# A change to a kernel

A Trainium2 kernel in raw Bass. Each change is traced through the code before it is run; then its result is given, and at the end why.

## The inputs

From the reference program:

~~~python
D_MODEL = 1024
BATCH = 1
SEQ = 1024
DEPTH = 1
D_MIX = D_MODEL
SSM_WIDTH = D_MIX // 2
SSM_GROUP = 16
SSM_GROUPS = SSM_WIDTH // SSM_GROUP
SSM_STATE = 64
MLA_HEADS = 4
QK_NOPE = 128
QK_ROPE = 64
QK_DIM = QK_NOPE + QK_ROPE
V_HEAD = 128
MLA_WIDTH = MLA_HEADS * V_HEAD
Q_LORA = 256
KV_LORA = 128
PLE_DIM = 256
ROPE_THETA = 10000.0
Q_BLOCK = 128
LN_EPS = 1e-5
RMS_EPS = 1e-6
DT_MIN = 1e-3
DT_MAX = 1e-1
MAX_POS_OFFSET = 4096
DEEPNORM_ALPHA = (2 * DEPTH) ** 0.25
DEEPNORM_BETA = (8 * DEPTH) ** -0.25
IN_SPLITS = (SSM_WIDTH, SSM_WIDTH, Q_LORA, KV_LORA, QK_ROPE, MLA_WIDTH)
D_IN = sum(IN_SPLITS)
IN_SPLIT_POINTS = tuple(int(v) for v in np.cumsum(IN_SPLITS)[:-1])
GRID_W = 64
HEAD_DIM = 64
N_HEADS_DIL = 8
N_HEADS_NA = 8
WIDTH_DIL = N_HEADS_DIL * HEAD_DIM
WIDTH_NA = N_HEADS_NA * HEAD_DIM
DIL_PATTERNS = ((128, 1), (512, 4), (2048, 16))
QUERY_BLOCK = 64
NA_ROWS_MAX = 8
NA_COLS = 16
T5_BUCKETS = 32
T5_MAX_DISTANCE = 1024
D_FF = 2816
CONV_WIDTH = 3
def setup_inputs(seed=0):
    out = dict(first_inputs(seed))
    for name, value in second_inputs(seed + 1).items():
        if name != "x":
            out[name + "_2"] = value
    return out
def setup_inputs(seed=0):
    import zlib
    import numpy as np
    out = dict(_drawn_inputs(seed))
    spreads = {}
    factors = {'a_re': 64.0,
     'a_im': 64.0,
     'log_dt': 64.0,
     'b_re': 64.0,
     'b_im': 64.0,
     'c_re': 64.0,
     'c_im': 64.0,
     'b_glu': 8.0,
     'q_norm_g': 8.0,
     'kv_norm_g': 8.0,
     'g_mix_2': 8.0,
     'g_ffn_2': 3.758,
     'conv_b_2': 8.0,
     'g_final_2': 2.704}
    for name, (base, spread) in spreads.items():
        noise = np.random.default_rng([zlib.crc32(name.encode()), seed]).standard_normal(out[name].shape)
        drawn = base * np.exp(spread * noise) if base else spread * noise
        out[name] = __import__('jax').numpy.asarray(drawn.astype(out[name].dtype))
    for name, factor in factors.items():
        out[name] = (out[name] * factor).astype(out[name].dtype)
    return out
~~~

## The kernel

This version passes the check below. Parts that the changes do not touch are left out, as marked.

~~~python
import math
from contextlib import ExitStack
import numpy as np
import concourse.bass as bass
from concourse import mybir
F32 = mybir.dt.float32
I32 = mybir.dt.int32
F32R = mybir.dt.float32r
ALU = mybir.AluOpType
ACT = mybir.ActivationFunctionType
P = 128
SEQ = 1024
D = 1024
FT = D // P
BANK = 512
# ... lines 16 to 24 left out
CHUNKS = SEQ // STEP
# ... lines 26 to 37 left out
for _name, _n in (("ln_emb_g", 8), ("ln_emb_b", 8), ("b_glu", 4), ("q_norm_g", 2), ("kv_norm_g", 1),
                  ("ln_g", 8), ("ln_b", 8), ("c", 8), ("b_ada", 48), ("g_mix", 8), ("g_ffn", 8),
                  ("conv_w", 3 * 2 * N_UP), ("conv_b", 2 * N_UP), ("g_final", 8)):
# ... lines 41 to 53 stand in the diff
        def cols(a, b, parts=P):
            if b <= FRONT * PAGE:
                return front[0:parts, a:b]
            return back[0:parts, a - FRONT * PAGE:b - FRONT * PAGE]
        def rounded_pages(name, a, n):
            return [nc.alloc_sbuf_tensor_at(f"{name}_{k}", [P, PAGE], F32R, offset=pages_at + at * PAGE * 4)[:, :]
                    for k, at in enumerate(range(a, a + n) if isinstance(a, int) else a)]
# ... lines 61 to 63 left out
        def page(a, n=1, off=0):
            return cols(a * PAGE + off, (a + n) * PAGE + off)
        def pages(a, n):
            return page(a, n).rearrange("p (k t) -> p k t", k=n)
        def two(b):
            return ps[:, b:b + 2, :].rearrange("p a b -> p (a b)")
# ... lines 70 to 90 left out
        ring = pages(0, RING)
        XN = pages(4, FT)
        XS = pages(12, 4)
        SS = page(12, 4).rearrange("p (i q n) -> p i q n", i=2, q=PAIRS)
        YF = pages(12, 4)
        GS = pages(16, 4)
        WB = page(20, 4).rearrange("p (i q n) -> p i q n", i=2, q=PAIRS)
        CQ = pages(20, 2)
# ... lines 99 to 101 left out
        GM = pages(24, 4)
# ... lines 103 to 108 left out
        _e0 = 40 * PAGE + 2 * PAIRS * 144
        EE = cols(_e0, _e0 + 2 * PAIRS * CHUNKS).rearrange("p (i q n) -> p i q n", i=2, q=PAIRS)
# ... lines 111 to 125 stand in the diff
        V2 = page(24, 4).rearrange("p (k d) -> p k d", k=8)
        OAT = pages(28, 4)
        DQ, DK, DVT = pages(28, 4), pages(24, 4), pages(38, 4)
# ... lines 129 to 132 left out
        QN2, ONT = pages(12, 4), pages(16, 4)
# ... lines 134 to 139 left out
        VTR = pages(16, 4)
        MRG, GT = pages(20, FT), pages(38, 2)
        U2_G, P1_G, U3_G, S2_G = (cols(40 * PAGE + BANK * k, 40 * PAGE + BANK * (k + 1)) for k in range(4))
        ACTV, UPB, UPC = pages(20, 6), pages(38, 2), pages(18, 2)
# ... lines 144 to 148 left out
        HV, HV2, H4 = pages(24, FT), pages(20, FT), pages(16, 4)
        X3, X4 = pages(12, FT), pages(4, FT)
        H_ALL = [nc.alloc_sbuf_tensor_at(n, [P, FT * PAGE], F32R, offset=pages_at + a * PAGE * 4)[:, :]
                 .rearrange("p (k t) -> p k t", k=FT) for n, a in (("h_high", 4), ("h_low", 42))]
        HH, HL = ([x[:, k, :] for k in range(FT)] for x in H_ALL)
        WR = rounded_pages("w_parts", 34, 4)
        WR_LAST = rounded_pages("w_parts_last", 42, 2)
        WR_1 = rounded_pages("w_parts_1", 36, 4)
        MH, ML = rounded_pages("mix_high", (15, 46, 48, 49, 42, 43, 44, 45), 8), \
            rounded_pages("mix_low", (16, 17, 18, 19, 24, 25, 26, 27), 8)
        UH, UL = rounded_pages("u_high", (12, 13, 14, 20, 21, 22, 23, 40), 8), \
            rounded_pages("u_low", (16, 17, 18, 19, 24, 25, 26, 27), 8)
        WR_PG = rounded_pages("w_parts_pg", (48, 49), 2)
        def w_parts_1(b):
            m = (b - B_WPG) // 2
            if m == 2:
# ... lines 165 to 169 left out
        GATE_FIRST = rounded_pages("gate_first", 20, 2)
        AR = rounded_pages("ffn_parts", (32, 33, 40, 41, 12, 13, 14, 15), 8)
        WR_UP = rounded_pages("up_parts", (16, 17, 34, 36, 35, 37), 6)
# ... lines 173 to 185 left out
        WR_OUT = rounded_pages("out_parts", (34, 36, 35, 37, 32, 33), 6)
# ... lines 187 to 229 left out
        def attention_pe(pe, A, bufs, items, per_turn, turns, before):
# ... lines 231 to 276 left out
        def attention_dve(dve, A, bufs, items, per_turn, turns, scale, before):
            SBUF, PTB = bufs
            n, step, used = len(items), 0, 0
            for what in steps_of(items, per_turn, turns):
# ... lines 281 to 306 left out
                if 0 <= j < n:
# ... lines 308 to 314 left out
                    dve.tensor_copy(PTB[j % 2][:, 0:h], two(4)[:, 0:h]).then_inc(S(f"{A}_pt_dve"), 1)
# ... lines 316 to 322 left out
        def attention_act(act, A, bufs, items, scale):
            SBUF, PTB = bufs
            n = len(items)
            for i in range(n + LAG):
# ... lines 327 to 335 left out
                if 0 <= j < n:
                    w = items[j][2]
                    if w > P:
# ... lines 339 to 342 left out
                        act.activation(PTB[j % 2][:, BANK:BANK + h], two(4)[:, BANK:BANK + h], ACT.Copy)\
# ... lines 344 to 347 left out
        BUFS_1 = ([page(20), page(22), page(21)], [page(47), page(23)])
        PT_IN = [BUFS_1[0][2], BUFS_1[0][0]]
        BUFS_2 = ([page(32), page(33), page(34)], [page(35), page(36)])
        def mla_items():
            items = []
            for h in range(MLA_HEADS):
# ... lines 354 to 364 stand in the diff
            turns = [(OBUF[h % 2], GM[:, h, :], GM[:, h, :]) for h in range(MLA_HEADS)]
            return items, 8, turns
# ... lines 367 to 374 left out
        def dl_pe(pe):
            for u in range(DL_UNITS + DL_OUT):
                if u < DL_UNITS:
# ... lines 378 to 381 left out
                    for i in range(2):
                        h = slice(64 * i, 64 * i + 64)
# ... lines 384 to 456 left out
        def dl_act(act):
            for u in range(DL_UNITS + DL_OUT):
# ... lines 459 to 473 left out
                if o >= 0 and o % 4 == 3:
                    hp, half = divmod(o // 4, 2)
# ... lines 476 to 496 left out
        def na_pe(pe):
            for u in range(NA_UNITS + OUT_LAG):
                if u < NA_UNITS:
                    hp, m, c0, n = na_unit(u)
# ... lines 501 to 520 left out
                if 0 <= o < NA_UNITS:
                    hp, m, c0, n = na_unit(o)
# ... lines 523 to 533 left out
        def na_dve(dve):
            for u in range(NA_UNITS + OUT_LAG):
                if u < NA_UNITS:
                    hp, m, c0, n = na_unit(u)
# ... lines 538 to 561 left out
        def na_act(act):
            for u in range(NA_UNITS + OUT_LAG):
# ... lines 564 to 583 left out
                if o >= 0 and o % 4 == 3:
                    hp, half = divmod(o // 4, 2)
# ... lines 586 to 610 left out
        def tiles_to(N, k):
            names = list(NORMS)
            return sum(NORMS[x] for x in names[:names.index(N)]) + k
# ... lines 614 to 630 left out
        def norm_pe(pe, N, kts, src, ones_, centered, T, ready=None, parts=FT):
            if centered:
# ... lines 633 to 637 left out
                spread_tiles(pe, T[2][:, 0:256]).then_inc(S("norm_mean_spread"), 1)
            for k in range(kts):
                pe.wait_ge(S("norm_square"), tiles_to(N, k + 1))
                sum_tiles(pe, 2, ones_, T[k % 2], k == 0, k == kts - 1).then_inc(S("norm_square_used"), 1)
            pe.wait_ge(S("norm_rstd"), norms_to(N))
            spread_tiles(pe, T[2][:, 256:512]).then_inc(S("norm_spread"), 1)
# ... lines 644 to 649 left out
        def square_act(act, N, k, src, T):
# ... lines 651 to 654 left out
            act.activation(T[k % 2], src(k), ACT.Square).then_inc(S("norm_square"), 1)
        def square_dve(dve, N, k, T):
# ... lines 657 to 661 left out
            dve.tensor_tensor(T[2], T[0] if k == 1 else T[2], T[k % 2], ALU.add).then_inc(S("tile_added"), 1)
        def sum_pe(pe, N, T):
            pe.wait_ge(S("tile_added"), added_to(N, ADDED[N] - 1))
            sum_tiles(pe, 0, ones[:], T[2], True, False)
            for k in range(ADDED[N], FT):
                pe.wait_ge(S("norm_square"), squares_to(N, k + 1))
                sum_tiles(pe, 0, ones[:], T[k % 2], False, k == FT - 1).then_inc(S("norm_square_used"), 1)
            pe.wait_ge(S("norm_rstd"), norms_to(N))
            spread_tiles(pe, T[2][:, 256:512]).then_inc(S("norm_spread"), 1)
# ... lines 671 to 716 left out
        def final_scale_dve(dve, h, k):
            dve.wait_ge(S("norm_spread"), norms_to("final") + h)
            x = half_of(X4[:, k, :], h).rearrange("p (j t) -> p j t", j=2)
            dve.scalar_tensor_tensor(x, x, V("g_final", k), FINAL_SPREAD[h], ALU.mult, ALU.mult)\
                .then_inc(S("norm_ready"), 1)
# ... lines 722 to 725 left out
        def squares_act(act, N, kts, src, epscol, centered, T):
            for k in range(kts):
                if centered:
                    act.wait_ge(S("norm_centred"), centred_to(N, k + 1))
                if k >= 2:
                    act.wait_ge(S("norm_square_used"), tiles_to(N, k - 1))
                act.activation(T[k % 2], src(k), ACT.Square).then_inc(S("norm_square"), 1)
            act.wait_ge(S("norm_square_used"), tiles_to(N, kts))
            act.activation(T[2][:, 256:512], ps[:, 2, 0:256], ACT.Sqrt, bias=eps[:, epscol:epscol + 1])\
                .then_inc(S("norm_std"), 1)
        def norm_act(act, N, kts, src, dst, gain, bias, epscol, centered, T):
            squares_act(act, N, kts, src, epscol, centered, T)
            for k in range(kts):
                act.wait_ge(S("norm_scaled"), tiles_to(N, k + 1))
                if bias is None:
                    act.activation(dst(k), dst(k), ACT.Copy, scale=gain(k)).then_inc(S("norm_ready"), 1)
                else:
                    act.activation(dst(k), dst(k), ACT.Identity, scale=gain(k), bias=bias(k))\
                        .then_inc(S("norm_ready"), 1)
# ... lines 745 to 748 left out
        def rstd_dve(dve, N, kts, src, centered, T, between=None):
            if centered:
                dve.wait_ge(S("norm_mean"), centred_to(N, FT) // FT)
                dve.tensor_copy(T[2][:, 0:256], ps[:, 0, 0:256]).then_inc(S("norm_stat_read"), 1)
# ... lines 753 to 759 left out
            dve.reciprocal(T[2][:, 256:512], T[2][:, 256:512]).then_inc(S("norm_rstd"), 1)
# ... lines 761 to 779 left out
        def latent_sums_pe(pe, i):
            pe.wait_ge(S("norm_square"), tiles_to("kv_norm", i + 1))
            ones_ = ones_q if i else ones_kv
            sum_tiles(pe, 7, ones_[:], TEMPS_2[i % 2], i < 2, i != 1).then_inc(S("norm_square_used"), 1)
        def latent_spread_pe(pe, N):
            pe.wait_ge(S("norm_rstd"), norms_to(N))
            if N == "q_norm":
                pe.wait_ge(S("norm_scaled"), tiles_to("kv_norm", 1))
            else:
                pe.wait_ge(S("z_free"), 16)
# ... lines 790 to 793 left out
        def latent_square_act(act, i):
            if i == 2:
                act.wait_ge(S("norm_square_used"), tiles_to("kv_norm", 1))
            act.activation(TEMPS_2[i % 2], latent(i)[0], ACT.Square).then_inc(S("norm_square"), 1)
        def latent_root_act(act, N, i):
            act.wait_ge(S("norm_square_used"), tiles_to("kv_norm", i + 1))
# ... lines 800 to 802 left out
        def latent_gain_act(act, i):
            x, _, gain = latent(i)
            act.wait_ge(S("norm_scaled"), tiles_to("kv_norm", i + 1))
            act.activation(x, x, ACT.Copy, scale=gain).then_inc(S("norm_ready"), 1)
# ... lines 807 to 915 left out
        def _(sp):
# ... lines 917 to 938 left out
            def slot_free(b):
# ... lines 940 to 942 left out
                if KINDS[o - B_WOUT] == "summed":
                    X = UP if o >= B_UP else OUT if o >= B_WOUT2 else GATES
                    n, half = divmod(o - X.base, 2)
# ... lines 946 to 995 left out
            def gates_out(n):
                sp.wait_ge(S("block_act"), GATES.act["s", 2 * n + 1] if n < FIRST else GATES.act["v", n])
                for half in range(2):
                    sp.dma_start(gate_spill[2 * n + half], GT[:, half, :]).then_inc(S("gates_out"), 16)
# ... lines 1000 to 1042 left out
            for h in range(2):
                for k in range(FT):
                    sp.wait_ge(S("norm_ready"), tiles_to("final", 8 * h + k + 1))
# ... lines 1046 to 1054 left out
        def _(pool):
# ... lines 1056 to 1088 left out
            pool.wait_ge(S("norm_ready"), tiles_to("q_norm", 2))
            for half in range(2):
                pool.dma_start(page(46)[64 * half:64 * half + 64, :], KR[0:64, :]).then_inc(S("kr_landed"), 16)
                pool.dma_start(page(47)[64 * half:64 * half + 64, :], KR[64:128, :]).then_inc(S("kr_landed"), 16)
            pool.wait_ge(S("dve_step"), DVE_STEP["cm_zero"])
            pool.dma_start(CM[:, SEQ - P:SEQ], t["causal"]).then_inc(S("cm_landed"), 16)
# ... lines 1095 to 1103 left out
            for k in range(4):
                pool.tensor_tensor(MH[k], GS[:, k, :], zero[:, 0:1].to_broadcast((P, PAGE)), ALU.add)\
                    .then_inc(S("pool_step"), 1)
                pool.wait_ge(S("pool_step"), POOL_STEP["zero"] + k + 1)
                pool.tensor_tensor(ML[k], GS[:, k, :], MH[k].bitcast(F32), ALU.subtract).then_inc(S("gs_split"), 1)
# ... lines 1109 to 1114 stand in the diff
                pool.wait_ge(S(f"w_landed{b % RING}"), i * (16 * per // RING) + 16 * (b // RING + 1))
                if (n >= 2 or per) and b < B_DOWN:
# ... lines 1117 to 1147 left out
                pool.tensor_tensor(low, raw, high.bitcast(F32), ALU.subtract).then_inc(S("w_split"), 1)
# ... lines 1149 to 1168 left out
                else:
                    split(B_WPG + x)
# ... lines 1171 to 1177 stand in the diff
            split_stage(B_V1, 4, 1)
            for j in range(8):
# ... lines 1180 to 1190 left out
            def gate_first(u):
                at, n = slice((u - 22) % 4 * 256, (u - 22) % 4 * 256 + 256), nth(B_MERGE)
# ... lines 1193 to 1196 left out
                if u < 26:
                    ins = pool.tensor_tensor(GATE_FIRST[0][:, at], raw, zero[:, 0:1].to_broadcast((P, 256)), ALU.add)
                else:
                    pool.wait_ge(S("w_high"), n + 1)
                    ins = pool.tensor_tensor(GATE_FIRST[1][:, at], raw, GATE_FIRST[0][:, at].bitcast(F32), ALU.subtract)
# ... lines 1202 to 1205 left out
            def split_sums(X, free):
                split0 = parts_before(X)
                for s, (n, p) in enumerate(X.order):
# ... lines 1209 to 1213 left out
                    if p == 1:
# ... lines 1215 to 1217 left out
                        pool.tensor_tensor(a11, a11, a21, ALU.subtract).then_inc(S("block_sum"), 1)
                    if p == (2 if X is OUT else 1):
# ... lines 1220 to 1224 left out
                        pool.tensor_tensor(s2, a22, a11, ALU.subtract).then_inc(S("block_sum"), 1)
# ... lines 1226 to 1237 left out
        def _(act):
            act.dma_start(small[:, 0:3 * PAIRS], t["ssm"][:, 0:3 * PAIRS]).then_inc(S("vec_landed"), 16)
            act.dma_start(vec[:], t["vec"]).then_inc(S("vec_landed"), 16)
            for h in range(4):
                act.dma_start(XN[:, 2 * h:2 * h + 2, :], t["xT"].rearrange("(k p) t -> p k t", p=P)
# ... lines 1243 to 1255 left out
            act.activation(sm(8), sm(5), ACT.Sin, scale=0.5).then_inc(S("act_step"), 1)
            act.wait_ge(S("eps_set"), 2)
# ... lines 1258 to 1263 stand in the diff
                if tile < 4:
                    dst = dst.rearrange("p (s n) -> p n s", s=STEP)
                    src = src.rearrange("p (n s) -> p n s", s=STEP)
                act.activation(dst, src, func).then_inc(S("z_free"), 1)
# ... lines 1268 to 1272 left out
            act.wait_ge(S("z_free"), 4)
# ... lines 1274 to 1301 left out
            act.activation(SIN, COS, ACT.Sin).then_inc(S("act_step"), 1)
            act.activation(page(47), COS, ACT.Sin, scale=0.5).then_inc(S("act_step"), 1)
            for x in range(24, 32):
# ... lines 1305 to 1314 left out
                    latent_root_act(act, "q_norm", 2)
                if x == 28:
# ... lines 1317 to 1337 stand in the diff
                    .then_inc(S("glu_sig"), 1)
            act.activation(na_sum[:, 0:1], eps[:, 0:1], ACT.Exp)
# ... lines 1340 to 1346 stand in the diff
            for m in range(8):
                act.wait_ge(S("u_ready"), m + 1)
                act.activation(UH[m], XN[:, m, :], ACT.Copy).then_inc(S("u_high"), 1)
            ada_read(16, 8)
            def pg_high(m):
                b = B_WPG + 2 * m
                act.wait_ge(S(f"w_landed{b % RING}"), 16 * (b // RING + 1))
                act.wait_ge(S("w_used"), B_WOUT + whole(b) - (2 if m < 5 else 1))
# ... lines 1355 to 1361 stand in the diff
            ada_read(24, 8)
            act.activation(stat[:, 0:1], eps[:, 0:1], ACT.Sqrt)
# ... lines 1364 to 1369 left out
            def biased(k):
                act.wait_ge(S("norm_scaled"), scaled_to(("z", k)))
                act.activation(HV[:, k, :], X2[:, k, :], ACT.Identity, bias=V("ln_b", k)).then_inc(S("norm_ready"), 1)
# ... lines 1373 to 1385 left out
            def mixed_high(k):
                act.wait_ge(S("norm_scaled"), scaled_to(("m", k)))
                act.activation(HH[k], X2[:, k, :], ACT.Identity, scale=gains[:, k:k + 1], bias=ada[:, k:k + 1])\
                    .then_inc(S("norm_ready"), 1)
# ... lines 1390 to 1420 left out
            for j in range(2):
                act.wait_ge(S("dil_v_tiles"), j + 1)
                act.activation(DVT[:, j, :], two(2 * j), ACT.Copy).then_inc(S("dil_v_act"), 1)
# ... lines 1424 to 1449 left out
            def partial(X, n, p, dst, before):
                act.wait_ge(S("tile_done"), X.done(n, p))
                if before:
                    act.wait_ge(S("block_dve"), before)
                act.activation(dst, ps[:, up_bank(n), :], ACT.Copy).then_inc(S("block_act"), 1)
            def gate_whole(i):
# ... lines 1456 to 1458 left out
                act.activation(GT[:, i % 2, :], two(2 * i), ACT.Sigmoid).then_inc(S("block_act"), 1)
# ... lines 1460 to 1549 left out
            for k in range(FT):
                act.wait_ge(S("norm_scaled"), tiles_to("rms_ffn", k + 1))
                act.activation(HH[k], HV2[:, k, :], ACT.Identity, scale=gains[:, 8 + k:9 + k], bias=ada[:, 24 + k:25 + k])\
                    .then_inc(S("h_high"), 1)
            for k in range(FT):
                act.activation(HV2[:, k, :], HV2[:, k, :], ACT.Identity, scale=gains[:, 8 + k:9 + k],
                               bias=ada[:, 24 + k:25 + k]).then_inc(S("norm_ready"), 1)
# ... lines 1557 to 1568 left out
            def centre(n, half, src):
                if n > 0:
                    act.wait_ge(S("ffn_ready"), n)
                act.activation(UPB[:, half, :], src, ACT.Identity, scale=one(conv, n + (2 + half) * N_UP),
                               bias=one(conv, n + (6 + half) * N_UP)).then_inc(S("block_act"), 1)
# ... lines 1574 to 1588 left out
            for half in range(2):
                act.wait_ge(S("tile_done"), UP_TILE + half + 1)
# ... lines 1591 to 1663 left out
        def _(dve):
            chain = [0]
            def link(ins):
                chain[0] += 1
                ins.then_inc(S("dve_chain"), 1)
                dve.wait_ge(S("dve_chain"), chain[0])
            def tt(o, a, b, op):
                link(dve.tensor_tensor(o, a, b, op))
# ... lines 1672 to 1693 left out
            dve.sem_inc(S("ones_set"), 1)
# ... lines 1695 to 1699 left out
            dve.sem_inc(S("dve_step"), 1)
# ... lines 1701 to 1755 left out
            dve.sem_inc(S("dve_step"), 1)
# ... lines 1757 to 1769 left out
            dve.sem_inc(S("dve_step"), 1)
# ... lines 1771 to 1784 left out
            dve.sem_inc(S("dve_step"), 1)
# ... lines 1786 to 1792 left out
            dve.sem_inc(S("dve_step"), 1)
# ... lines 1794 to 1810 left out
            n1 = slice(0, CHUNKS - 1)
# ... lines 1812 to 1814 left out
            tt(S0[:, :, 1:], T2[:, :, n1], S0[:, :, 1:], ALU.subtract)
            tt(T2[:, :, n1], S1[:, :, n1], E0[:, :, n1], ALU.mult)
            tt(S1[:, :, 1:], T2[:, :, n1], T1[:, :, n1], ALU.add)
            link(dve.memset(S0[:, :, 0:1], 0.0))
            link(dve.memset(S1[:, :, 0:1], 0.0))
            dve.sem_inc(S("dve_step"), 1)
            pos_i = page(47).bitcast(I32)
            dve.wait_ge(S("pos_landed"), 16)
            link(dve.tensor_copy(COS, pos_i))
            dve.wait_ge(S("consts_landed"), 64)
            link(dve.tensor_scalar(COS, COS, rope_c[:, 0:1], None, ALU.mult))
            reduce_angle(COS, SIN)
            dve.sem_inc(S("dve_step"), 1)
            dve.wait_ge(S("act_step"), ACT_STEP["rope_sin"])
            link(dve.tensor_scalar(SIN, SIN, rope_c[:, 1:2], None, ALU.mult))
            tt(COS, page(47), page(47), ALU.mult)
            link(dve.tensor_scalar(COS, COS, -2.0, 1.0, ALU.mult, ALU.add))
            latent_dve(dve, "kv_norm", (0,))
            latent_dve(dve, "q_norm", (1, 2))
# ... lines 1834 to 1858 stand in the diff
                                       GS[:, m, :].rearrange("p (n s) -> p s n", s=STEP),
                                       page(20 + m % 2).rearrange("p (s n) -> p s n", s=STEP), ALU.mult))
                dve.sem_inc(S("glu_used"), 1)
# ... lines 1862 to 1870 left out
            attention_dve(dve, "mla", BUFS_1, *mla_items(), MLA_SCALE, last_gated)
# ... lines 1872 to 1879 stand in the diff
                dve.wait_ge(S("u_high"), k + 1)
                dve.tensor_tensor(UL[k], XN[:, k, :], UH[k].bitcast(F32), ALU.subtract).then_inc(S("u_split"), 1)
            link(dve.scalar_tensor_tensor(small[:, 272:280], VV("ln_g"), 1.0 / D, VV("ln_g"), ALU.mult, ALU.mult))
            link(dve.scalar_tensor_tensor(small[:, 280:288], VV("ln_g"), 1.0 / D, VV("ln_b"), ALU.mult, ALU.mult))
            tt(B_SQUARE, VV("ln_b"), VV("ln_b"), ALU.mult)
            for weights, x in ((SUM_G2, small[:, 272:280]), (SUM_GB, small[:, 280:288])):
                link(dve.tensor_copy(weights, x.unsqueeze(2).to_broadcast((P, FT, 32))))
            for i in range(2):
                for j in range(4):
# ... lines 1889 to 1891 left out
                    dve.tensor_tensor(X2[:, m, :], XN[:, m, :], X2[:, m, :], ALU.add)\
# ... lines 1893 to 1899 left out
            def modulation_1():
# ... lines 1901 to 1903 left out
                dve.sem_inc(S("gains_made"), 1)
# ... lines 1905 to 1917 left out
            def mean_square():
                dve.wait_ge(S("norm_square_used"), tiles_to("rms_mix", FT))
# ... lines 1920 to 1922 left out
                dve.sem_inc(S("mean_square"), 1)
# ... lines 1924 to 1934 left out
            def mixed_norm(k):
                dve.wait_ge(S("norm_stat_read"), 4)
                dve.wait_ge(S("norm_ready"), y_ready(k))
                dve.tensor_tensor(X2[:, k, :], HV[:, k, :], RSTD_MIX, ALU.mult).then_inc(S("norm_scaled"), 1)
            def low_mix(k):
                dve.wait_ge(S("h_high"), k + 1)
                dve.tensor_tensor(HL[k], H4[:, k % 4, :], HH[k].bitcast(F32), ALU.subtract).then_inc(S("h_split"), 1)
# ... lines 1942 to 1955 left out
            for j in range(2, 4):
                dve.wait_ge(S("dil_v_tiles"), j + 1)
                dve.tensor_copy(DVT[:, j, :], two(2 * j)).then_inc(S("dil_v_dve"), 1)
# ... lines 1959 to 1973 left out
            dve.sem_inc(S("gains_made"), 1)
# ... lines 1975 to 1978 left out
            def sum_4(X, n):
# ... lines 1980 to 1982 left out
                dve.tensor_tensor(a12, a12, s2, ALU.subtract).then_inc(S("block_dve"), 1)
# ... lines 1984 to 1997 left out
            def branch_low(k):
                dve.wait_ge(S("h_high"), H_BRANCH + k + 1)
                dve.tensor_tensor(BL[k], OAT[:, k, :] if k < 4 else ONT[:, k - 4, :], BH[k].bitcast(F32),
                                  ALU.subtract).then_inc(S("h_split"), 1)
# ... lines 2002 to 2034 left out
            def out_low(what, dst, src, high):
                dve.wait_ge(S("h_high"), OUT_PART[what])
                dve.tensor_tensor(dst, src, high.bitcast(F32), ALU.subtract).then_inc(S("h_split"), 1)
            def out_t(what, dst, a, b):
                dve.tensor_tensor(dst, a, b, ALU.subtract).then_inc(S("block_dve"), 1)
                dve.wait_ge(S("block_dve"), OUT.dve[what])
            def out_sum(n, p, what, tile, t):
# ... lines 2042 to 2049 left out
                if what in ("c21", "c12"):
                    dve.wait_ge(S("block_dve"), OUT.dve[what, n])
                    dve.sem_inc(S("x3_ready"), 1)
            def merged(m):
# ... lines 2054 to 2057 left out
                dve.tensor_tensor(a, a, two(bank), ALU.mult).then_inc(S("branch_read"), 1)
                dve.tensor_tensor(b, b, two(bank + 2), ALU.mult).then_inc(S("branch_read"), 1)
# ... lines 2060 to 2124 left out
            low(H_FFN, lambda k: HV2[:, k, :], lambda k: dve.wait_ge(S("norm_ready"), tiles_to("rms_ffn", k + 1)))
            def t_sum(i, dst, a, b):
                dve.tensor_tensor(dst, a, b, ALU.subtract).then_inc(S("block_dve"), 1)
                dve.wait_ge(S("block_dve"), UP.dve["t", i])
            def t_low(i):
                dve.wait_ge(S("h_high"), H_UP + i)
                dve.tensor_tensor(T_LOW[i - 1], T_SUM[i - 1] if i < 4 else quarter(HV2, 1, 0),
                                  T_HIGH[i - 1].bitcast(F32), ALU.subtract).then_inc(S("h_split"), 1)
            def taps(n, half, src):
                y = UPB[:, half, :]
                dve.wait_ge(S("block_act"), centred_up(n, half))
                dve.scalar_tensor_tensor(y[:, 1:], src[:, :SEQ - 1], one(conv, n + (half * N_UP)), y[:, 1:],
                                         ALU.mult, ALU.add).then_inc(S("block_dve"), 1)
                dve.wait_ge(S("block_dve"), UP.dve["left_" + "vg"[half], n])
                dve.scalar_tensor_tensor(y[:, :SEQ - 1], src[:, 1:], one(conv, n + ((4 + half) * N_UP)),
                                         y[:, :SEQ - 1], ALU.mult, ALU.add).then_inc(S("block_dve"), 1)
# ... lines 2141 to 2217 left out
        def _(pe):
# ... lines 2219 to 2281 left out
            with_ada((0, 8), 0, 0, "z_tile", "z_free", xn,
                     lambda k: pe.wait_ge(S("norm_ready"), tiles_to("ln_emb", k + 1)))
# ... lines 2284 to 2303 left out
            with_ada((8, 12), 0, 0, "z_tile", "z_free", xn)
# ... lines 2305 to 2315 left out
            with_ada((12, 16), 0, 0, "z_tile", "z_free", xn)
            pe.wait_ge(S("dve_step"), DVE_STEP["states_ready"])
            pe.wait_ge(S("tm_landed"), 16 * STEP)
            for x in range(24, 32):
                pe.wait_ge(S("ssm_ps_read"), x - 1)
                r, odd = (x - 24) // 2, x % 2
                h = slice(64 * odd, 64 * odd + 64)
# ... lines 2323 to 2339 left out
            pe.wait_ge(S("norm_scaled"), tiles_to("q_norm", 2))
            pe.wait_ge(S("norm_ready"), tiles_to("kv_norm", 1))
            b = B_UKV
# ... lines 2343 to 2373 stand in the diff
                    pe.wait_ge(S("ssm_ps_read"), 32)
# ... lines 2375 to 2396 stand in the diff
                block_landed(B_PP + m // 4)
# ... lines 2398 to 2409 stand in the diff
            def split_with_ada(base, a0, done, free, before, high, low, first, ready, columns):
                for m in range(first, 8):
                    n = nth(base + 2 * m)
                    pe.wait_ge(S("w_split"), n + 1)
# ... lines 2414 to 2420 stand in the diff
            split_with_ada(B_WOUT, 16, "wo_tile", "u_ready", "pp_free", MH, ML, 0, mixed,
                           [{}] + [{4: 16 + m} for m in range(7)])
            for m in range(2):
                pe.wait_ge(S("w_split"), nth(B_WPG + 2 * m) + 1)
                pe.wait_ge(S("u_ready"), 7 + m)
                for k in range(FT):
                    if m == 0:
                        pe.wait_ge(S("u_high"), k + 1)
                    for i, w_ in enumerate(w_parts_1(B_WPG + 2 * m)):
                        for nt in range(2):
                            pe.matmul(ps[:, 2 * m + nt, :], w_[:, k * P:(k + 1) * P], UH[k][:, nt * BANK:(nt + 1) * BANK],
                                      start=k == 0 and i == 0, stop=False)
            for k in range(FT):
                pe.wait_ge(S("u_split"), k + 1)
                for m in range(2):
                    for nt in range(2):
                        mm = pe.matmul(ps[:, 2 * m + nt, :], w_parts_1(B_WPG + 2 * m)[0][:, k * P:(k + 1) * P],
                                       UL[k][:, nt * BANK:(nt + 1) * BANK], start=False, stop=k == FT - 1)
                        if k == FT - 1 and m and nt == 0:
                            mm.then_inc(S("w_used"), 1)
                    if k == FT - 1:
                        mm.then_inc(S("pg_tile"), 1)
                if k == 5:
                    ada_column(24, "raw_used")
            split_with_ada(B_WPG, 24, "pg_tile", "pg_free", "u_ready", UH, UL, 2, None,
                           {2: {4: 25}, 3: {}, 4: {2: 26, 4: 27}, 5: {}, 6: {0: 28, 6: 29}, 7: {6: 30}})
# ... lines 2447 to 2455 left out
            for k in range(FT):
                pe.wait_ge(S("norm_square"), tiles_to("ln_1", k + 1))
# ... lines 2458 to 2508 left out
            def values(A, base):
# ... lines 2510 to 2520 left out
                for b in range(4):
                    pe.wait_ge(S("w_split"), nth(base + b) + 1)
                    if A == "dil" and b == 0:
                        for k in range(2):
                            pe.wait_ge(S("norm_ready"), y_ready(k, "h"))
# ... lines 2526 to 2540 left out
                pe.sem_inc(S("w_used"), 1)
# ... lines 2542 to 2597 left out
            pe.sem_inc(S("w_used"), 1)
# ... lines 2599 to 2620 left out
            pe.sem_inc(S("w_used"), 1)
# ... lines 2622 to 2654 left out
            def up_first():
# ... lines 2656 to 2674 left out
                pe.wait_ge(S("norm_scaled"), tiles_to("rms_ffn", FT))
            up_first()
            for half in range(2):
                n = nth(B_UP + 2 + half)
                pe.wait_ge(S("w_split"), n + 1)
                products(4 + 2 * half, *w_parts_up(2 + half), HH, HL, "w_used").then_inc(S("tile_done"), 1)
# ... lines 2681 to 2811 left out
~~~

## The check

Each version is built for the chip and then run in the instruction-level simulator with its race detector on. The run must end, and the outputs must be finite and agree with the reference within bounds. A version can fail by a data race, a semaphore race, a deadlock, NaN or inf, wrong values, a read of memory that it has not written, or a refusal by the build. The simulator fills memory that was never written with NaN and refuses most reads of bytes that still belong to an earlier tile.

## Change 1, to the kernel above

~~~diff
--- before.py
+++ after.py
@@ -41,13 +41,20 @@
     VEC[_name] = (_at, _n)
     _at += _n
 N_VEC = _at
+ONE_COUNT = {"kv_tile": ("z_tile", 16), "q_tile": ("z_tile", 28), "qr_tile": ("z_tile", 32), "glu_tile": ("z_tile", 34),
+             "pp_tile": ("z_tile", 38), "wo_tile": ("z_tile", 46), "pg_tile": ("z_tile", 54),
+             "kv_free": ("z_free", 16), "q_free": ("z_free", 28), "yg_ready": ("z_free", 32), "glu_sig": ("z_free", 36),
+             "pp_free": ("z_free", 40)}
 def program(nc, t, out):
     with ExitStack() as ctx:
         sems = {}
         def S(name):
+            name = ONE_COUNT.get(name, (name, 0))[0]
             if name not in sems:
                 sems[name] = ctx.enter_context(nc.semaphore(name))
             return sems[name]
+        def T(name, n):
+            return S(name), ONE_COUNT[name][1] + n if name in ONE_COUNT else n
         front = ctx.enter_context(nc.sbuf_tensor("front", [P, FRONT * PAGE], F32))
         back = ctx.enter_context(nc.sbuf_tensor("back", [P, (PAGES - FRONT) * PAGE], F32))
         pages_at = nc.sbuf_base - PAGES * PAGE * 4
@@ -111,15 +118,19 @@
         _bc = 48 * PAGE + 512
         BC = cols(_bc, _bc + 4 * 256).rearrange("p (i q c) -> p i q c", i=4, q=PAIRS)
         KB = cols(_bc + 1024, _bc + 1024 + 512).rearrange("p (i q c) -> p i q c", i=2, q=PAIRS)
-        QN, QR, KN = pages(28, 4), pages(32, 4), pages(36, 4)
+        QNH, QNL = rounded_pages("q_high", 28, 4), rounded_pages("q_low", 4, 4)
+        KNH, KNL = rounded_pages("k_high", 36, 4), rounded_pages("k_low", 8, 4)
+        QRS = rounded_pages("q_rot_parts", 32, 4)
+        KRH, KRL = rounded_pages("k_rot_high", 44, 1)[0], rounded_pages("k_rot_low", 14, 1)[0]
         VT = pages(40, 4).rearrange("p k (a d) -> p (k a) d", a=2)
-        KROT, CM = page(44), page(45)
+        CM = page(45)
         COS, SIN = page(48), page(49)
         OBUF = [page(12 + i).rearrange("p (k d) -> p k d", k=8) for i in range(2)]
         PP = pages(28, FT)
         X2, X2_SUM = pages(42, FT), page(15)
         def sm(x):
             return small[:, x * PAIRS:(x + 1) * PAIRS]
+        xn_dram = nc.dram_tensor("embedded", (P, FT, SEQ), F32, kind="Internal").ap()
         x_dram = nc.dram_tensor("ssm_in_by_feature", (512, SEQ), F32, kind="Internal").ap()
         y_dram = nc.dram_tensor("ssm_out_by_feature", (512, SEQ), F32, kind="Internal").ap()
         K2 = pages(20, 4)
@@ -354,11 +365,15 @@
                 for qb in range(8):
                     w = (qb + 1) * P
                     q = slice(qb * P, (qb + 1) * P)
-                    sc = []
-                    for c0 in range(0, w, BANK):
-                        c1 = min(w, c0 + BANK)
-                        sc.append((c0, c1, QN[:, h, q], KN[:, h, c0:c1], True, False))
-                        sc.append((c0, c1, QR[:, h, q], KROT[:, c0:c1], False, True))
+                    sc, half = [], slice(64 * (h % 2), 64 * (h % 2) + 64)
+                    wide = 256 if qb == 0 else 768 if qb == 4 else w
+                    for c0 in range(0, wide, BANK):
+                        c1 = min(wide, c0 + BANK)
+                        sc.append((c0, c1, QNH[h][:, q], KNH[h][:, c0:c1], True, False))
+                        sc.append((c0, c1, QNH[h][:, q], KNL[h][:, c0:c1], False, False))
+                        sc.append((c0, c1, QNL[h][:, q], KNH[h][:, c0:c1], False, False))
+                        sc.append((c0, c1, QRS[h][:, q], KRH[:, c0:c1], False, False))
+                        sc.append((c0, c1, QRS[h][half, q], KRL[half, c0:c1], False, True))
                     items.append((sc, CM[:, SEQ - w:SEQ], w,
                                   lambda k, h=h: VT[:, k, h * P:(h + 1) * P], P,
                                   OBUF[h % 2][:, qb, :]))
@@ -1109,6 +1124,8 @@
             for k in range(2):
                 pool.wait_ge(S("mla_turned"), 30 + k)
                 pool.dma_start(PT_IN[k], t["pT"][k * P:(k + 1) * P, :]).then_inc(S("p_landed"), 16)
+            pool.wait_ge(S("mla_turned"), 32)
+            pool.dma_start(XN, xn_dram).then_inc(S("xn_back"), 16)
             pool.wait_ge(S("mla_out"), 32)
             def split(b, i=0, per=0):
                 n, more = nth(b), KINDS[b - B_WOUT:b - B_WOUT + per].count("split")
@@ -1171,7 +1188,7 @@
             pool.memset(relb[0:33, :], 1.0).then_inc(S("pool_step"), 1)
             pool.wait_ge(S("pool_step"), POOL_STEP["relb_ones"])
             pool.dma_start(relb[0:32, :], t["rel_bias"]).then_inc(S("relb_landed"), 16)
-            pool.wait_ge(S("pg_tile"), 8)
+            pool.wait_ge(*T("pg_tile", 8))
             pool.memset(page(22)[0:HEADS2, :], MASKED).then_inc(S("pool_step"), 1)
             pool.dma_start(page(20, 2)[0:33, :], t["onehot"]).then_inc(S("onehot_landed"), 16)
             pool.wait_ge(S("ple_ready"), 8)
@@ -1258,6 +1275,8 @@
             act.activation(stat[:, 0:1], eps[:, 0:1], ACT.Sqrt)
             norm_act(act, "ln_emb", FT, lambda k: XN[:, k, :], lambda k: XN[:, k, :],
                      lambda k: V("ln_emb_g", k), lambda k: V("ln_emb_b", k), 0, True, TEMPS_1)
+            act.wait_ge(S("norm_ready"), tiles_to("ln_emb", FT))
+            act.dma_start(xn_dram, XN).then_inc(S("xn_in_dram"), 16)
             def z(tile, dst, func):
                 act.wait_ge(S("z_tile"), tile + 1)
                 src = two(2 * (tile % 2))
@@ -1317,21 +1336,21 @@
                     latent_gain_act(act, 1)
                     latent_gain_act(act, 2)
             for m in range(4):
-                act.wait_ge(S("kv_tile"), m + 1)
-                act.activation(KN[:, m, :], two(2 * (m % 2)), ACT.Copy).then_inc(S("kv_free"), 1)
+                act.wait_ge(*T("kv_tile", m + 1))
+                act.activation(KNH[m], two(2 * (m % 2)), ACT.Copy).then_inc(S("kv_free"), 1)
             ada_read(0, 16)
             for kt in range(8):
-                act.wait_ge(S("kv_tile"), 4 + kt + 1)
+                act.wait_ge(*T("kv_tile", 4 + kt + 1))
                 act.activation(VT[:, kt, :], ps[:, kt % 4, :], ACT.Copy).then_inc(S("kv_free"), 1)
             act.wait_ge(S("y_in_dram"), 16 * STEP)
             for m in range(4):
-                act.wait_ge(S("q_tile"), m + 1)
-                act.activation(QN[:, m, :], two(2 * (m % 2)), ACT.Copy).then_inc(S("q_free"), 1)
+                act.wait_ge(*T("q_tile", m + 1))
+                act.activation(QNH[m], two(2 * (m % 2)), ACT.Copy).then_inc(S("q_free"), 1)
             act.wait_ge(S("yf_landed"), 16)
             for k in range(4):
                 act.activation(YF[:, k, :], YF[:, k, :], ACT.Gelu_apprx_tanh).then_inc(S("yg_ready"), 1)
             for m in range(4):
-                act.wait_ge(S("glu_tile"), m + 1)
+                act.wait_ge(*T("glu_tile", m + 1))
                 if m >= 2:
                     act.wait_ge(S("glu_used"), m - 1)
                 act.activation(page(20 + m % 2), two(2 * (m % 2)), ACT.Sigmoid, bias=V("b_glu", m))\
@@ -1340,7 +1359,7 @@
             attention_act(act, "mla", BUFS_1, mla_items()[0], MLA_SCALE)
             act.wait_ge(S("mla_scores_read"), 32 + MLA_HEADS)
             for m in range(8):
-                act.wait_ge(S("pp_tile"), m + 1)
+                act.wait_ge(*T("pp_tile", m + 1))
                 act.activation(PP[:, m, :], two(2 * (m % 2)), ACT.Copy).then_inc(S("pp_free"), 1)
                 if m % 2:
                     act.activation(MH[4 + m // 2], GM[:, m // 2, :], ACT.Copy).then_inc(S("gm_high"), 1)
@@ -1355,7 +1374,7 @@
                 act.wait_ge(S("w_high"), nth(b))
                 act.activation(w_parts_1(b)[0], ring[:, b % RING, :], ACT.Copy).then_inc(S("w_high"), 1)
             for m in range(8):
-                act.wait_ge(S("pg_tile"), m + 1)
+                act.wait_ge(*T("pg_tile", m + 1))
                 act.activation(X2[:, m, :], two(2 * (m % 2)), ACT.Sigmoid).then_inc(S("pg_free"), 1)
                 for h in {0: (3,), 1: (4,), 3: (5,), 4: (6,), 5: (7,)}.get(m, ()):
                     pg_high(h)
@@ -1834,25 +1853,34 @@
             dve.wait_ge(S("norm_ready"), tiles_to("q_norm", 2))
             link(dve.memset(CM, 0.0))
             dve.sem_inc(S("dve_step"), 1)
-            link(dve.memset(QR, 0.0))
+            dve.wait_ge(S("xn_in_dram"), 16)
+            dve.wait_ge(S("z_tile"), 16)
+            for m in range(4):
+                dve.wait_ge(*T("kv_free", m + 1))
+                dve.tensor_tensor(KNL[m], two(2 * (m % 2)), KNH[m].bitcast(F32), ALU.subtract).then_inc(S("k_low"), 1)
             dve.wait_ge(S("kr_landed"), 64)
             dve.wait_ge(S("ssm_ps"), 32)
-            tt(KROT, page(46), COS, ALU.mult)
-            tt(page(46), page(47), SIN, ALU.mult)
-            tt(KROT, KROT, page(46), ALU.add)
+            tt(page(46), page(46), COS, ALU.mult)
+            tt(page(47), page(47), SIN, ALU.mult)
+            tt(page(46), page(46), page(47), ALU.add)
+            link(dve.tensor_copy(KRH, page(46)))
+            tt(KRL, page(46), KRH.bitcast(F32), ALU.subtract)
+            for m in range(4):
+                dve.wait_ge(*T("q_free", m + 1))
+                dve.tensor_tensor(QNL[m], two(2 * (m % 2)), QNH[m].bitcast(F32), ALU.subtract).then_inc(S("q_low"), 1)
             for m in range(2):
-                dve.wait_ge(S("qr_tile"), m + 1)
-                for i in range(2):
-                    h = slice(64 * i, 64 * i + 64)
-                    tt(QR[h, 2 * m + i, :], two(4 * m)[h, :], COS[h, :], ALU.mult)
+                dve.wait_ge(*T("qr_tile", m + 1))
+                tt(page(47), two(4 * m), COS, ALU.mult)
                 tt(page(46), two(4 * m + 2), SIN, ALU.mult)
                 dve.sem_inc(S("qr_free"), 1)
+                tt(page(47), page(47), page(46), ALU.add)
                 for i in range(2):
-                    h = slice(64 * i, 64 * i + 64)
-                    tt(QR[h, 2 * m + i, :], QR[h, 2 * m + i, :], page(46)[h, :], ALU.add)
+                    own, other = slice(64 * i, 64 * i + 64), slice(64 - 64 * i, 128 - 64 * i)
+                    link(dve.tensor_copy(QRS[2 * m + i][own, :], page(47)[own, :]))
+                    tt(QRS[2 * m + i][other, :], page(47)[own, :], QRS[2 * m + i][own, :].bitcast(F32), ALU.subtract)
             dve.sem_inc(S("dve_step"), 1)
             def gated(m):
-                dve.wait_ge(S("glu_sig"), m + 1)
+                dve.wait_ge(*T("glu_sig", m + 1))
                 tt(page(20 + m % 2), page(20 + m % 2), YF[:, m, :], ALU.mult)
             def gated_state(m):
                 link(dve.tensor_tensor(GS[:, m, :].rearrange("p (n s) -> p s n", s=STEP),
@@ -1872,8 +1900,9 @@
             for k in range(4):
                 dve.wait_ge(S("gm_high"), k + 1)
                 dve.tensor_tensor(ML[4 + k], GM[:, k, :], MH[4 + k].bitcast(F32), ALU.subtract).then_inc(S("gm_split"), 1)
+            dve.wait_ge(S("xn_back"), 16)
             for m in range(8):
-                dve.wait_ge(S("wo_tile"), m + 1)
+                dve.wait_ge(*T("wo_tile", m + 1))
                 dve.scalar_tensor_tensor(XN[:, m, :], XN[:, m, :], ALPHA, two(2 * (m % 2)),
                                          ALU.mult, ALU.add).then_inc(S("u_ready"), 1)
             for k in range(8):
@@ -2343,31 +2372,35 @@
             block_landed(B_UKV)
             for m in range(4):
                 if m >= 2:
-                    pe.wait_ge(S("kv_free"), m - 1)
+                    pe.wait_ge(*T("kv_free", m - 1))
+                    pe.wait_ge(S("k_low"), m - 1)
                 tile(2 * (m % 2), b % RING, lambda k: CKV, kts=1, at=m * P).then_inc(S("kv_tile"), 1)
                 if m == 0:
                     ada_column(15, "w_used")
             for kt in range(8):
                 if kt == 0:
-                    pe.wait_ge(S("kv_free"), 4)
+                    pe.wait_ge(*T("kv_free", 4))
+                    pe.wait_ge(S("k_low"), 4)
                 if kt >= 4:
-                    pe.wait_ge(S("kv_free"), kt + 1)
+                    pe.wait_ge(*T("kv_free", kt + 1))
                 mm = pe.matmul(ps[:, kt % 4, :], CKV[:, kt * P:(kt + 1) * P], ring[:, b % RING, BANK:2 * BANK],
                                start=True, stop=True).then_inc(S("kv_tile"), 1)
-            pe.wait_ge(S("kv_tile"), 12)
+            pe.wait_ge(*T("kv_tile", 12))
             pe.sem_inc(S("w_used"), 1)
             pe.wait_ge(S("norm_ready"), tiles_to("q_norm", 2))
-            pe.wait_ge(S("kv_free"), 12)
+            pe.wait_ge(*T("kv_free", 12))
             block_landed(B_UQ)
             for m in range(4):
                 if m >= 2:
-                    pe.wait_ge(S("q_free"), m - 1)
+                    pe.wait_ge(*T("q_free", m - 1))
+                    pe.wait_ge(S("q_low"), m - 1)
                 mm = tile(2 * (m % 2), B_UQ % RING, lambda k: CQ[:, k, :], kts=2, at=m * P, step=BANK)
                 mm.then_inc(S("q_tile"), 1)
-            pe.wait_ge(S("q_tile"), 4)
+            pe.wait_ge(*T("q_tile", 4))
             pe.sem_inc(S("w_used"), 1)
             block_landed(B_UQ + 1)
-            pe.wait_ge(S("q_free"), 4)
+            pe.wait_ge(*T("q_free", 4))
+            pe.wait_ge(S("q_low"), 4)
             for m in range(2):
                 if m == 1:
                     pe.wait_ge(S("ada_read"), 1)
@@ -2375,22 +2408,22 @@
                 tile(4 * m, (B_UQ + 1) % RING, lambda k: CQ[:, k, :], kts=2, at=m * P, step=BANK)
                 tile(4 * m + 2, (B_UQ + 1) % RING, lambda k: CQ[:, k, :], kts=2, at=(2 + m) * P, step=BANK)\
                     .then_inc(S("qr_tile"), 1)
-            pe.wait_ge(S("qr_tile"), 2)
+            pe.wait_ge(*T("qr_tile", 2))
             pe.sem_inc(S("w_used"), 1)
-            pe.wait_ge(S("yg_ready"), 4)
+            pe.wait_ge(*T("yg_ready", 4))
             pe.wait_ge(S("qr_free"), 1)
             for m in range(4):
                 block_landed(B_GLU + m // 2)
                 if m >= 2:
-                    pe.wait_ge(S("glu_sig"), m - 1)
+                    pe.wait_ge(*T("glu_sig", m - 1))
                 mm = tile(2 * (m % 2), (B_GLU + m // 2) % RING, lambda k: YF[:, k, :], kts=4,
                           at=(m % 2) * P, step=2 * P)
                 mm.then_inc(S("glu_tile"), 1)
                 if m % 2:
-                    pe.wait_ge(S("glu_tile"), m + 1)
+                    pe.wait_ge(*T("glu_tile", m + 1))
                     pe.sem_inc(S("w_used"), 1)
             pe.wait_ge(S("dve_step"), DVE_STEP["rotary_ready"])
-            attention_pe(pe, "mla", BUFS_1, *mla_items(), lambda i: pe.wait_ge(S("glu_sig"), 3 + i) if i < 2 else None)
+            attention_pe(pe, "mla", BUFS_1, *mla_items(), lambda i: pe.wait_ge(*T("glu_sig", 3 + i)) if i < 2 else None)
             pe.wait_ge(S("mla_scores_read"), 32 + MLA_HEADS - 1)
             pe.wait_ge(S("p_landed"), 32)
             for m in range(8):
@@ -2398,12 +2431,12 @@
                 if m == 1:
                     pe.wait_ge(S("mla_scores_read"), 32 + MLA_HEADS)
                 elif m >= 2:
-                    pe.wait_ge(S("pp_free"), m - 1)
+                    pe.wait_ge(*T("pp_free", m - 1))
                 mm = tile(2 * (m % 2), (B_PP + m // 4) % RING, lambda k: PT_IN[k], kts=2,
                           at=(m % 4) * P, step=BANK)
                 mm.then_inc(S("pp_tile"), 1)
                 if m % 4 == 3:
-                    pe.wait_ge(S("pp_tile"), m + 1)
+                    pe.wait_ge(*T("pp_tile", m + 1))
                     pe.sem_inc(S("w_used"), 1)
             def mixed(k):
                 pe.wait_ge(S("gs_split" if k < 4 else "gm_split"), k % 4 + 1)
@@ -2414,7 +2447,7 @@
                     if m >= 2:
                         pe.wait_ge(S(free), m - 1)
                     else:
-                        pe.wait_ge(S(before), 7 + m)
+                        pe.wait_ge(*T(before, 7 + m))
                     products(2 * (m % 2), *w_parts_1(base + 2 * m), high, low, "w_used" if m else None,
                              None if m else ready, columns=columns[m]).then_inc(S(done), 1)
                 ada_last(a0 + 7, "raw_used", "w_used")
~~~

### Trace

1. Diff inventory.
- ONE_COUNT folds twelve names into `z_tile` and `z_free`; `T(name, n)` adds the base.
- Layout: QNH pages 28–31, QNL 4–7, KNH 36–39, KNL 8–11, QRS 32–35, KRH 44, KRL 14. New DRAM tensor `xn_dram`.
- `mla_items`: five products per piece, `wide` of at least 256 columns in the last piece.
- Pool: `xn_back` load after `mla_turned` 32; `pg_tile` wait through T.
- Activation: store of XN, KNH and QNH copies, waits through T.
- Vector: CM, then KNL, KRH, KRL, QNL, QRS; `xn_back` wait; `wo_tile` through T.
- PE: T waits, plus `k_low` and `q_low`.

2. Merged tile counts. There are 16 z tiles. kv adds 4+8=12, giving 28. q adds 4, giving 32. qr adds 2, giving 34. glu adds 4, giving 38. pp adds 8, giving 46. wo adds 8, giving 54. Each equals the next base. All increments ride on PE matmuls, and the Trainium skill states that matmuls complete in program order. On `z_free`: 16, +12=28, +4=32, +4=36, +4=40, which also match. The printed increments are all on Activation, a strict FIFO. The counts close.

3. Is any printed wait left in the old numbering? `split_with_ada` keeps `pe.wait_ge(S(free), m - 1)`. Its `free` is "u_ready" or "pg_free", neither of which is a key. `before="pp_free"` goes through T: 40+7=47 and 40+8=48. `before="u_ready"` passes through unchanged. `latent_spread_pe` waits for `z_free` 16, the true z count. The name T is shadowed only by parameters such as `T` in `norm_pe`, which use their own argument. This closes.

4. Are XN's pages 4–11 free for the low parts? The Activation store waits for `norm_ready` at the end of ln_emb and increments `xn_in_dram`. Vector waits for `xn_in_dram` 16, so all data has landed, and for `z_tile` 16, so the last z product has read XN. Only then does `KNL[0]` write page 8. QNL comes later on the same queue. Closed by those two waits.

5. Return of XN. Pool waits for `mla_turned` 32. Since `PT_IN[0]` (page 21, used by item 29, 29%3=2) waits for 30 and `PT_IN[1]` (page 20, item 30) waits for 31, value 32 belongs to item 31. Its scores were read before its turn, so QNL and KNL are finished. Vector waits for `xn_back` 16 before `u_ready`. The order from store to load runs through Vector and PE. Closed.

6. PSUM sharing at KNL. Activation copies `two(2*(m%2))` and increments `kv_free`; Vector waits for m+1 and then reads the same banks. PE refills for m=2 only after `kv_free` 1 and `k_low` 1. kt=0 waits for 4 and 4. For q, m=2 waits for `q_free` 1 and `q_low` 1, and qr waits for 4. No collision is left. As for a cycle, `k_low` needs the XN store, `z_tile` and `kv_free` only, none of which waits for kv tile m+2. Closed.

7. Score products. For qb=0, wide=256. For qb=4, w=640 and wide=768: pieces 0–512 and 512–768. For qb=7, pieces are 0–512 and 512–1024. Each starts on its first product and stops on the fifth. The fourth uses all 128 partitions: QRS has rounded high in `own` and low in `other`, and KRH holds k twice, since `page(46)` was loaded in both halves. The fifth takes high q against KRL in `half`. The algebra is q_high*k_high + q_low*k_high + q_high*k_low. Extra columns hold finite products and only `w` columns belong to the item. The copy to `other` takes both inputs from `own`, so the starts match. Closed.

8. Rotary temporaries. `page(46)` and `page(47)` are overwritten in place through `tt`, each followed by a `dve_chain` wait. PTB also uses page 47, but PE attention begins only after `rotary_ready`. Closed.

9. Who else owns page 14 while KRL lives there? `rounded_pages("k_rot_low", 14, 1)` is page 14. `YF = pages(12, 4)` covers pages 12, 13, 14 and 15, so `YF[:, 2, :]` is exactly page 14. KRL is written by `tt(KRL, page(46), KRH.bitcast(F32), ALU.subtract)` and must survive through `KRL[half, c0:c1]` in all 32 items.

10. Lifetime of `YF[:, 2, :]`. A DMA fills YF and raises `yf_landed`. Activation waits for `yf_landed` 16 and applies Gelu to k=0..3, so k=2 rewrites page 14. PE reads every YF k for the four glu tiles, and `gated(2)` reads it again. All this lies before or at the beginning of attention. OBUF uses pages 12 and 13 only, so page 14 looks free only once gating is over. KRL, however, is written before the q low parts, ahead of gating.

11. Do the new waits separate the KRL write and the Gelu write? KRL precedes `q_low` 1 on Vector; PE waits for `q_low` 1 before q tile 2; Activation copies that tile before Gelu. The two writes are therefore ordered, KRL first. Gelu then destroys KRL's bytes, and nothing rewrites KRL afterwards.

12. Is the DMA into YF ordered with the KRL write? Before KRL, Vector waits for `kr_landed` 64, `ssm_ps` 32, `k_low`'s predecessors and its own chain; none of these names `yf_landed`. The load follows the y data in DRAM, and the printed producers of that data do not depend on KRL. The issuing lines of the load are left out. In the printed Vector code nothing orders the load before KRL, and no new semaphore is raised after KRL for a loader; the first increment after it is `q_low`, awaited by PE. The earlier layout had KROT on page 44, so an unchanged loader had no reason to wait for this write. The page 14 DMA write and the Vector write are thus unordered.

13. If the load lands first, KRL corrupts `YF[:, 2, :]` and the glu products. If it lands later, attention multiplies by Gelu values where the small k remainder should be. Either order also spoils the numbers.

14. Weighing. The counts, the XN round trip and the PSUM hand-offs hold. Page 14 has two live owners at once. Wrong values follow on every schedule, but the unordered DMA write against the Vector write comes before any output comparison, and the race detector should report it. The remaining doubt is an unseen wait in the loader. The forecast is a data race on page 14.

Verdict before the run: it fails with a data race (chance of passing: 4 in 100).

### Result

The version failed with a data race.

~~~text
RaceCondition: Single-core race (core 0)
WRITE(k_rot_low_0_70) without proper synchronization with prior op WRITE(back) that updates yf_landed to 16, but this WRITE only waited on yf_landed >= 0. The prior op is SDMA packets on SWDGE queue 0 (qPoolDynamic) engines 0,1,2,3,4,5,6,7,8,9,10,11,12,13,14,15 (#30 on engine 0).
Prior Instruction I-1079 :  PL DMACopy wait:S[y_in_dram]>=128 out=[dt.float32@back_set:[[38912, 128], [1024, 4], [1, 1024]]] in=[dt.float32@ssm_out_by_feature_set:[[1024, 128], [131072, 4], [1, 1024]]] queue=qPoolDynamic mode=Copy oob_is_err=True cce_op=AluOpType.bypass single_packet=False ant_dge_precooked=False  update:S[yf_landed]+=16
Current Instruction I-5725 : DVE TensorTensor wait:S[dve_chain]>=238 out=[dt.float32r@k_rot_low_0_70_set:[[1024, 128], [1, 1024]]] in=[dt.float32@back_set+34816:[[38912, 128], [1, 1024]], dt.float32@k_rot_high_0_69_set:[[1024, 128], [1, 1024]]] op=AluOpType.subtract  update:S[dve_chain]++1
~~~

## Trying a fix

Step 12 found it: prior I-1079 loads `YF` and raises `yf_landed` to 16; current I-5725 writes `k_rot_low` after `dve_chain` 238, guaranteeing only `yf_landed` 0. Page 46 supplies KRL's lifetime if rotary scratch moves into QRS pages and `MH[1]` waits for `mla_turned` 32.

~~~diff
--- before.py
+++ after.py
@@ -122,5 +122,5 @@
         KNH, KNL = rounded_pages("k_high", 36, 4), rounded_pages("k_low", 8, 4)
         QRS = rounded_pages("q_rot_parts", 32, 4)
-        KRH, KRL = rounded_pages("k_rot_high", 44, 1)[0], rounded_pages("k_rot_low", 14, 1)[0]
+        KRH, KRL = rounded_pages("k_rot_high", 44, 1)[0], rounded_pages("k_rot_low", 46, 1)[0]
         VT = pages(40, 4).rearrange("p k (a d) -> p (k a) d", a=2)
         CM = page(45)
@@ -1118,4 +1118,6 @@
             pool.wait_ge(S("glu_used"), 4)
             for k in range(4):
+                if k == 1:
+                    pool.wait_ge(S("mla_turned"), 32)
                 pool.tensor_tensor(MH[k], GS[:, k, :], zero[:, 0:1].to_broadcast((P, PAGE)), ALU.add)\
                     .then_inc(S("pool_step"), 1)
@@ -1872,7 +1874,7 @@
                 dve.wait_ge(*T("qr_tile", m + 1))
                 tt(page(47), two(4 * m), COS, ALU.mult)
-                tt(page(46), two(4 * m + 2), SIN, ALU.mult)
+                tt(page(32 + 2 * m), two(4 * m + 2), SIN, ALU.mult)
                 dve.sem_inc(S("qr_free"), 1)
-                tt(page(47), page(47), page(46), ALU.add)
+                tt(page(47), page(47), page(32 + 2 * m), ALU.add)
                 for i in range(2):
                     own, other = slice(64 * i, 64 * i + 64), slice(64 - 64 * i, 128 - 64 * i)
~~~

KRL leaves YF and replaces the rotated key in place on page 46. Each sine product sits on `QRS[2 * m]`'s page and is consumed before that page is filled. Pool's added wait keeps `MH[1]` off KRL until the last scores are read and changes no count. A left-out user of page 46, a left-out dependence on early Pool work, or a second hidden fault remains possible, but a pass is likelier. Chance of passing: 77 in 100.

The patched version passed the check.

The pass confirms that moving `KRL` off page 14 removes the reported race; no hunk was tested alone, and the patched version was not run on a chip. It cures the fault. Given up: Pool's remaining `MH` and `ML` work and both `PT_IN` loads now wait behind `mla_turned` 32, so none of it starts before the last item is turned, and the later waits for 30, 31 and 32 become redundant. Page 46's left-out users were not listed.

## Why change 1 failed

The rule comes from the message: two writes to the same bytes need an order. Here an order alone would not do, because the bytes also need one owner from the first write to the last read, and Activation's Gelu rewrites that page before attention reads it. Before the change `KROT` was on page 44, outside YF.

A chip would be harmed: the Trainium skill (the architecture page) calls unsynchronised access to one memory a real hazard, and by the code Gelu destroys `KRL` in either order (not run).

The trace in hindsight. The trace's forecast was right, by the true cause. Steps 9 to 12 decided it: page 14 is `YF[:, 2, :]`, and no printed Vector wait before the `KRL` write names `yf_landed`.

Recounting the bases 16, 28, 32, 34, 38, 46 and 54, the `z_free` bases up to 40, and items 29 and 30 on pages 21 and 20 gives the trace's numbers.

Step 12 rested on a left-out loader, and the message settles it: the load's own wait is for `y_in_dram`, which Vector's `KRL` write does not hold back.

To carry over. When a new long-lived buffer is placed on an existing page, list every view covering that page, DMA destinations and in-place rewrites included, and compare their lifetimes and waits with the new buffer's first write and last read.
